# A change to a kernel

A Trainium2 kernel in Tile. Each change is traced through the code before it is run; then its result is given, and at the end why.

## The inputs

From the reference program:

~~~python
D_MODEL = 2048
BATCH = 1
SEQ = 512
DEPTH = 1
DEC_BATCH = 8
DEC_SEQ = 8
PAST_LEN = 2048
PAGE_SIZE = 128
SSM_EXPAND = 2
D_INNER = SSM_EXPAND * D_MODEL
SSM_HEAD_DIM = 64
SSM_HEADS = D_INNER // SSM_HEAD_DIM
SSM_GROUPS = 8
SSM_HPG = SSM_HEADS // SSM_GROUPS
SSM_STATE = 128
CONV_WIDTH = 4
GN = SSM_GROUPS * SSM_STATE
CONV_DIM = D_INNER + 2 * GN
SSD_CHUNK = 128
ATTN_HEAD_DIM = 64
ATTN_Q_HEADS = D_MODEL // ATTN_HEAD_DIM
ATTN_KV_HEADS = ATTN_Q_HEADS // 4
ATTN_REP = ATTN_Q_HEADS // ATTN_KV_HEADS
ATTN_WIDTH = ATTN_Q_HEADS * ATTN_HEAD_DIM
KV_WIDTH = ATTN_KV_HEADS * ATTN_HEAD_DIM
WINDOW = 128
N_BUCKETS = 32
MAX_EXACT = N_BUCKETS // 2
MAX_DISTANCE = WINDOW
RMS_EPS = 1e-6
OFF_Z = 0
OFF_XBC = OFF_Z + D_INNER
OFF_DT = OFF_XBC + CONV_DIM
OFF_Q = OFF_DT + SSM_HEADS
OFF_K = OFF_Q + ATTN_WIDTH
OFF_V = OFF_K + KV_WIDTH
OFF_GA = OFF_V + KV_WIDTH
OFF_MIX_S = OFF_GA + ATTN_WIDTH
OFF_MIX_A = OFF_MIX_S + D_MODEL
IN_COLS = OFF_MIX_A + D_MODEL
def setup_inputs(seed: int = 0) -> dict:
    key = jax.random.key(seed)
    ks = jax.random.split(key, 20)
    f32 = jnp.float32
    w_buf = min(WINDOW, PAST_LEN)
    def nrm(k, shape, scale):
        return scale * jax.random.normal(k, shape, f32)
    dt0 = jnp.exp(jax.random.uniform(ks[10], (DEPTH, SSM_HEADS), f32, math.log(1e-3), math.log(1e-1)))
    return {
        'x_prompt': nrm(ks[0], (BATCH, SEQ, D_MODEL), 1.0),
        'x_sample': nrm(ks[1], (DEC_BATCH, DEC_SEQ, D_MODEL), 1.0),
        'cache_k': nrm(ks[2], (DEPTH, DEC_BATCH, w_buf, ATTN_KV_HEADS, ATTN_HEAD_DIM), 1.0),
        'cache_v': nrm(ks[3], (DEPTH, DEC_BATCH, w_buf, ATTN_KV_HEADS, ATTN_HEAD_DIM), 1.0),
        'state_conv': nrm(ks[4], (DEPTH, DEC_BATCH, CONV_WIDTH - 1, CONV_DIM), 1.0),
        'state_ssm': nrm(ks[5], (DEPTH, DEC_BATCH, SSM_HEADS, SSM_HEAD_DIM, SSM_STATE), 0.1),
        'norm_w': 1.0 + nrm(ks[6], (DEPTH, D_MODEL), 0.02),
        'w_in': nrm(ks[7], (DEPTH, D_MODEL, IN_COLS), D_MODEL ** -0.5),
        'conv_w': nrm(ks[8], (DEPTH, CONV_WIDTH, CONV_DIM), CONV_WIDTH ** -0.5),
        'conv_b': nrm(ks[9], (DEPTH, CONV_DIM), 0.02),
        'dt_bias': dt0 + jnp.log(-jnp.expm1(-dt0)),
        'a_log': jnp.log(jax.random.uniform(ks[11], (DEPTH, SSM_HEADS), f32, 1.0, 16.0)),
        'd_skip': 1.0 + nrm(ks[12], (DEPTH, SSM_HEADS), 0.1),
        'ssm_norm_w': 1.0 + nrm(ks[13], (DEPTH, D_INNER), 0.02),
        'w_ssm_branch': nrm(ks[14], (DEPTH, D_INNER, D_MODEL), D_INNER ** -0.5),
        'attn_sinks': nrm(ks[15], (DEPTH, ATTN_Q_HEADS), 0.5),
        'w_attn_branch': nrm(ks[16], (DEPTH, ATTN_WIDTH, D_MODEL), ATTN_WIDTH ** -0.5),
        'w_out': nrm(ks[17], (DEPTH, D_MODEL, D_MODEL), D_MODEL ** -0.5),
        'rel_bias': nrm(ks[18], (N_BUCKETS, ATTN_Q_HEADS), 0.5),
        'final_norm_w': 1.0 + nrm(ks[19], (D_MODEL,), 0.02),
    }
def setup_inputs(seed=0):
    import zlib
    import numpy as np
    out = dict(_drawn_inputs(seed))
    spreads = {}
    factors = {'ssm_norm_w': 49.551,
     'attn_sinks': 200.0,
     'rel_bias': 28.746,
     'final_norm_w': 24.633,
     'w_attn_branch': 3.425}
    for name, (base, spread) in spreads.items():
        noise = np.random.default_rng([zlib.crc32(name.encode()), seed]).standard_normal(out[name].shape)
        drawn = base * np.exp(spread * noise) if base else spread * noise
        out[name] = __import__('jax').numpy.asarray(drawn.astype(out[name].dtype))
    for name, factor in factors.items():
        out[name] = (out[name] * factor).astype(out[name].dtype)
    return out
~~~

## The kernel

This version passes the check below. Parts that the changes do not touch are left out, as marked.

~~~python
import math
from contextlib import ExitStack
import numpy as np
import concourse.bass as bass
import concourse.tile as tile
from concourse import mybir
from concourse._compat import with_exitstack
F32 = mybir.dt.float32
F32R = mybir.dt.float32r
AF = mybir.ActivationFunctionType
ALU = mybir.AluOpType
PSUM = bass.MemoryType.PSUM
P = 128
D = 2048
KT = D // P
NP_TOK = 512
NB = 8
NQ = 8
NS = NB * NQ
T = NP_TOK + NS
TH = T // 2
DI = 4096
H = 64
G = 8
CONV = 6144
HEADS = 32
KVW = 512
WIN = 128
EPS = 1e-6
NEG = -1e30
OFF_XBC = DI
OFF_DT = OFF_XBC + CONV
OFF_Q = OFF_DT + H
OFF_K = OFF_Q + D
OFF_V = OFF_K + KVW
OFF_GA = OFF_V + KVW
OFF_MS = OFF_GA + D
OFF_MA = OFF_MS + D
BL = 383
N_A = 40
FIRST = 6
MIXES = (2, 2, 3, 6)
MIXES_S = (1, 1, 1, 1, 1, 1, 1, 1)
N_E = 14
N_C = 18
N_K = 18
def AP(t, off, dims):
    return bass.AP(t.tensor, t.offset + off, [list(d) for d in dims])
class Weights:
    def __init__(self, nc, pool):
        self.nc, self.pool = nc, pool
    def load(self, src):
        raw = self.pool.tile([P, 8, P], F32, tag="raw", name="raw", bufs=2)
        self.nc.sync.dma_start(out=raw, in_=src)
        return raw
    def split(self, raw, pin=lambda ins: ins):
        nc = self.nc
        wh = self.pool.tile([P, 8, P], F32R, tag="wh", name="wh")
        wl = self.pool.tile([P, 8, P], F32R, tag="wl", name="wl")
        pin(nc.scalar.activation(wh, raw, AF.Copy))
        pin(nc.vector.tensor_tensor(out=wl, in0=raw, in1=wh, op=ALU.subtract))
        return wh, wl
@with_exitstack
def hybrid(ctx, tc, x_prompt, x_sample, cache_k, cache_v, state_conv, state_ssm, norm_w, w_in, conv_w,
# ... lines 65 to 69 left out
    ten, vec, act, pool, sync = nc.tensor, nc.vector, nc.scalar, nc.gpsimd, nc.sync
    dram = ctx.enter_context(tc.tile_pool(name="dram", bufs=1, space=bass.MemoryType.DRAM))
    pers = ctx.enter_context(tc.tile_pool(name="pers", bufs=1))
    wp = ctx.enter_context(tc.tile_pool(name="wp", bufs=3))
    acts = ctx.enter_context(tc.tile_pool(name="acts", bufs=1))
    pb = ctx.enter_context(tc.tile_pool(name="pb", bufs=4, space=PSUM))
    ms = ExitStack()
    pm = ms.enter_context(tc.tile_pool(name="pm", bufs=2, space=PSUM))
    W = Weights(nc, wp)
    def act_pair(k):
        return (acts.tile([P, T], F32R, tag=f"ah{k}", name=f"ah{k}"),
                acts.tile([P, T], F32R, tag=f"al{k}", name=f"al{k}"))
    def bank(shape=None):
        return pb.tile(shape or [P, 512], F32, tag="bank", name="bank")
    def scratch(shape, name):
        return dram.tile(shape, F32, tag=name, name=name)
    o_d = scratch([D, T], "o_d")
    y_d = scratch([DI, T], "y_d")
    ms_d = scratch([D, T], "ms_d")
    ma_d = scratch([D, T], "ma_d")
    bias_d = scratch([HEADS * P * BL], "bias_d")
    biass_d = scratch([HEADS * 3056 + 64], "biass_d")
    sink_d = scratch([HEADS, 8], "sink_d")
    z_d = scratch([DI, T], "z_d")
    ga_d = scratch([D, T], "ga_d")
    xb_d = scratch([D // 2, TH], "xb_d")
    oh_d = scratch([HEADS * BL], "oh_d")
    ea_d = scratch([H, T], "ea_d")
    acs_d = scratch([H, T], "acs_d")
    e4_d = scratch([H, 4], "e4_d")
    e8_d = scratch([H, 8], "e8_d")
    def pers_tile(shape, name):
        return pers.tile(shape, F32, tag=name, name=name)
    ident = pers_tile([P, P], "ident")
    tri = pers_tile([P, P], "tri")
    stri = pers_tile([64, 64], "stri")
    own = pers_tile([P, 4], "own")
    prm = pers_tile([P, 272], "prm")
    dsk = pers_tile([P, 32], "dsk")
    eps = pers_tile([P, 1], "eps")
    sinkb = pers_tile([P, HEADS], "sinkb")
    sinks_s = pers_tile([P, 4], "sinks_s")
    dt_n = pers_tile([P, 5, H], "dt_n")
    dtd_n = pers_tile([P, 5, H], "dtd_n")
    acs_n = pers_tile([P, 5, H], "acs_n")
    cd_b = pers_tile([P, H, 4], "cd_b")
    dec_s = pers_tile([P, 32, 8], "dec_s")
    ones = pers.tile([P, P], F32R, tag="ones", name="ones")
    sync.dma_start(out=ident, in_=c_ident)
    act.activation(ones, ident, AF.Identity, bias=1.0, scale=0.0)
    vec.memset(eps, EPS)
    def rsqrt(o, tmp, var, rows, pin=lambda ins: ins):
        pin(act.activation(o[:rows], var[:rows], AF.Sqrt))
        pin(vec.reciprocal(o[:rows], o[:rows]))
        vec.scalar_tensor_tensor(out=tmp[:rows], in0=o[:rows], scalar=var[:rows], in1=o[:rows], op0=ALU.mult,
                                 op1=ALU.mult)
        vec.tensor_scalar(out=tmp[:rows], in0=tmp[:rows], scalar1=-0.5, scalar2=1.5, op0=ALU.mult, op1=ALU.add)
        vec.tensor_tensor(out=o[:rows], in0=o[:rows], in1=tmp[:rows], op=ALU.mult)
    xstk = ExitStack()
    xp = xstk.enter_context(tc.tile_pool(name="xp", bufs=1))
    act.activation(eps, ident[:, 0:1], AF.Sqrt)
    vec.memset(eps, EPS)
    xn, sts = {}, {}
    order = (4, 2, 3, 0, 1)
    raws = []
    for b in order:
        if b in (0, 1):
            c0 = OFF_MA + b * P
            raws.append(W.load(w_in[0][:1024, c0:c0 + P].rearrange("(k p) n -> p k n", p=P)))
        src = x_prompt[0, b * P:(b + 1) * P, :] if b < 4 else x_sample.rearrange("b q d -> (b q) d")
        xt = xp.tile([P if b < 4 else NS, D], F32, tag=f"x{b}", name=f"x{b}")
# ... lines 141 to 143 left out
    pr = [xp.tile([n, P], F32, tag=f"pr{i}", name=f"pr{i}") for i, n in enumerate((P, 112, 32))]
    cw = conv_w[0].rearrange("i (j p) -> (i j) p", p=P)
    nwr = xp.tile([16, P], F32, tag="nwr", name="nwr")
# ... lines 147 to 151 left out
    def squares(b):
        rows = P if b < 4 else NS
        st = xp.tile([P, 8], F32, tag=f"st{b}", name=f"st{b}")
        junk, junk2 = (xp.tile([P, 1024], F32, tag=t_, name=t_) for t_ in ("junk", "junk2"))
        act.activation(junk[:rows], xn[b][:, :1024], AF.Square, accum_out=st[:rows, 0:1])
        act.activation(junk2[:rows], xn[b][:, 1024:], AF.Square, accum_out=st[:rows, 1:2])
        sts[b] = st
    def normed(b, pin=lambda ins: ins):
        rows = P if b < 4 else NS
        xt, st = xn[b], sts[b]
        pin(vec.tensor_tensor(out=st[:rows, 2:3], in0=st[:rows, 0:1], in1=st[:rows, 1:2], op=ALU.add))
        vec.tensor_scalar(out=st[:rows, 3:4], in0=st[:rows, 2:3], scalar1=1.0 / D, scalar2=EPS, op0=ALU.mult,
                          op1=ALU.add)
        rsqrt(st[:, 4:5], st[:, 5:6], st[:, 3:4], rows, pin)
        for eng, lo, hi in ((vec, 0, 256), (vec, 256, 1024), (pool, 1024, D)):
            eng.tensor_scalar(out=xt[:, lo:hi], in0=xt[:, lo:hi], scalar1=st[:rows, 4:5], scalar2=None, op0=ALU.mult)
    pin = tc.keep_in_program_order
    pp = bank()
    nw_t = xp.tile([P, 16], F32, tag="nw_t", name="nw_t")
# ... lines 171 to 182 left out
    hk = [act_pair(k) for k in range(KT)]
    hb = [[[[t[:, j * TH:(j + 1) * TH] for t in hk[8 * i + k]] for k in range(8)] for j in range(2)] for i in range(2)]
    first = []
    def parts_of(dst, src, nw):
        ah, al = dst
        act.activation(ah, src, AF.Identity, scale=nw)
        vec.scalar_tensor_tensor(out=al, in0=src, scalar=nw, in1=ah, op0=ALU.mult, op1=ALU.subtract)
    def to_hx(k, blocks):
        lo = blocks[0] * P if 0 in blocks else 256
        ps = bank()
        for b in blocks:
            n = P if b < 4 else NS
            ten.transpose(ps[:, b * P - lo:b * P - lo + n], xn[b][:, k * P:(k + 1) * P], ident[:n, :n])
        nw = nw_t[:, k:k + 1]
# ... lines 197 to 212 left out
    xstk.close()
    now = {}
    def open_pools(attention):
        stk = now["stack"] = ExitStack()
        if attention:
            cp = kp = stk.enter_context(tc.tile_pool(name="ap", bufs=N_A))
            now["s"] = stk.enter_context(tc.tile_pool(name="as", bufs=3))
        else:
            kp = stk.enter_context(tc.tile_pool(name="kp", bufs=N_K))
            now["r"] = stk.enter_context(tc.tile_pool(name="rp", bufs=2))
            now["s"] = stk.enter_context(tc.tile_pool(name="sp", bufs=3))
            cp = stk.enter_context(tc.tile_pool(name="cp", bufs=N_C))
        now["c"], now["k"], now["kt"] = cp, kp, "c" if attention else "k"
    def cten(name="c", dt=F32):
        return now["c"].tile([P, T], dt, tag="c", name=name)
    def kten(shape, name="k", dt=F32):
        return now["k"].tile(shape, dt, tag=now["kt"], name=name)
    jobs, quick = [], []
    def pump_one(q):
        while q:
            try:
                next(q[0])
                return True
            except StopIteration:
                q.pop(0)
        return False
    pace = {"rate": 8, "at": 0}
    def pump():
        pump_one(quick)
        pace["at"] += pace["rate"]
        while pace["at"] >= 8:
            pace["at"] -= 8
            pump_one(jobs)
    def drain():
        while quick or jobs:
            pump()
    def wait(n):
        for _ in range(n):
            yield
    def run_main(tiles, had=()):
# ... lines 253 to 257 left out
        def prep(n):
            if n < len(flat) and n not in ready:
                i, c = flat[n]
                ready[n] = W.split(W.load(tiles[i][0][c]))
        def step(n, kk, only=(0, 1)):
# ... lines 263 to 265 left out
            if i not in sums:
                sums[i] = pm.tile([P, 2, 512], F32, tag="ps", name="ps")
# ... lines 268 to 291 left out
    def run_pairs(cols, ops, takes, after=None):
        n = len(cols)
        st = [{} for _ in cols]
        def load(p, *names):
            for x in names if p < n else ():
                c, kh = cols[p] + P * (x in ("A21", "A22")), x in ("A12", "A22")
                t_ = (rs if kh else wp).tile([P, 8, P], F32, tag="rs" if kh else "raw", name="raw",
                                             bufs=5 if kh else 2)
                sync.dma_start(out=t_, in_=win[1024 * kh:1024 * kh + 1024, c:c + P].rearrange("(k p) n -> p k n", p=P))
                st[p][x] = t_
        def sum_(p, x):
            if p >= n:
                return
            s_ = st[p]
            if x in ("S1", "S2"):
                s_[x] = rs.tile([P, 8, P], F32, tag="rs", name="raw", bufs=5)
            else:
                s_[x] = s_["A21" if x == "S3" else "S2"]
            a, b, op = {"S1": ("A21", "A22", ALU.add), "S2": ("S1", "A11", ALU.subtract),
                        "S3": ("A11", "A21", ALU.subtract), "S4": ("A12", "S2", ALU.subtract)}[x]
            vec.tensor_tensor(out=s_[x], in0=s_[a], in1=s_[b], op=op)
        def split(p, i):
            if p < n:
                st[p][i] = W.split(st[p][("A11", "S2", "S1", "S3", "A12", "S4", "A22")[i]])
        def etile(name):
            return ev.tile([P, TH], F32, tag="e", name=name)
# ... lines 318 to 320 left out
            def add(o, b):
                vec.tensor_tensor(out=o, in0=ps, in1=b, op=ALU.add)
                return o
# ... lines 324 to 343 left out
        for p in range(n):
            for i in range(7):
# ... lines 346 to 360 left out
                st[p]["ps", i] = p1.tile([P, 512], F32, tag="ps", name="ps") if i < 4 else st[p]["ps", (0, 2, 3)[i - 4]]
# ... lines 362 to 372 left out
    def in_loads(col):
        v = win[:, col:col + P].rearrange("(c k p) n -> c p k n", p=P, k=8)
        return [v[c] for c in range(2)]
    def sq(t):
        return t.rearrange("p (a b) -> p a b", a=2)
    def bias_job():
        rb, parts_ = ev.tile([P, TH], F32, tag="e", name="rb"), []
        pool.dma_start(out=rb[:32, :HEADS], in_=rel_bias)
        for lo, hi in ((0, TH), (TH, BL)):
            o_, b_ = (ev.tile([P, TH], F32, tag="e", name="x")[:32, :hi - lo] for _ in range(2))
            pool.dma_start(out=o_, in_=c_buckets[:, lo:hi])
            pool.dma_start(out=b_, in_=c_band[:, lo:hi])
            parts_.append((lo, hi, o_, b_))
        yield from wait(8)
        pbk = bank()
        for lo, hi, o_, b_ in parts_:
            ten.matmul(pbk[:32, lo:hi], rb[:32, :HEADS], o_, start=True, stop=True)
            vec.tensor_tensor(out=o_, in0=pbk[:32, lo:hi], in1=b_, op=ALU.add)
            pool.dma_start(out=AP(oh_d, lo, [[BL, HEADS], [1, hi - lo]]), in_=o_)
        yield from wait(16)
        pool.dma_start(out=AP(biass_d, 120, [[3056, 32], [383, 8], [1, 143]]),
                       in_=AP(oh_d, 120, [[BL, 32], [0, 8], [1, 143]]))
        for h in range(0, HEADS, 2):
            yield from wait(56)
            tc.keep_in_program_order(pool.dma_start(
                out=AP(bias_d, h * P * BL, [[P * BL, 2], [BL, P], [1, BL]]),
                in_=AP(oh_d, h * BL, [[BL, 2], [0, P], [1, BL]])))
    kT, vnat = [None] * 4, []
    def take_k(i):
        def f(ps):
            kT[i] = cten("kT")
            act.activation(sq(kT[i]), ps[:, :, :TH], AF.Copy)
            quick.append(knat_job(i))
        return f
# ... lines 407 to 421 left out
    def store_kv(out_p, out_s, cache, tp, ts):
        sync.dma_start(out=out_p[0, 0].rearrange("t h d -> t (h d)"), in_=tp)
        for b in range(NB):
            sync.dma_start(out=out_s[0, b, 120:128].rearrange("t h d -> t (h d)"), in_=ts[8 * b:8 * b + 8])
        quick.append(copy_job(out_s, cache))
    def copy_job(out_s, cache):
        for b in range(0, NB, 2):
            tc.keep_in_program_order(pool.dma_start(
                out=out_s[0, b:b + 2, 0:120].rearrange("b t h d -> b (t h d)"),
                in_=cache[0, b:b + 2, 8:128].rearrange("b t h d -> b (t h d)")))
            yield from wait(12)
    def take_v(i):
        def f(ps):
            vt = cten("vT")
            act.activation(sq(vt), ps[:, :, :TH], AF.Copy)
            quick.append(v_job(i, vt))
        return f
# ... lines 439 to 455 left out
    def take_q(m, t):
        def f(ps):
            for u in range(2):
                qs = qT[m, 2 * t + u] = cten("qs", F32R)
                me, other = slice(64 * u, 64 * u + 64), slice(64 - 64 * u, 128 - 64 * u)
                act.activation(sq(qs)[me], ps[me, :, :TH], AF.Copy, scale=0.125)
                vec.scalar_tensor_tensor(out=sq(qs)[other], in0=ps[me, :, :TH], scalar=0.125, in1=sq(qs)[me],
                                         op0=ALU.mult, op1=ALU.subtract)
            q0 = q_s[m, t] = now["s"].tile([P, NS], F32, tag="qs", name="q0", bufs=8)
            act.activation(q0, ps[:, 1, 512 - TH:TH], AF.Copy, scale=0.125)
            if t == 3:
                jobs.append(attn_job(m))
        return f
    def attn_job(m):
# ... lines 470 to 476 left out
        for hf in range(2):
# ... lines 478 to 484 left out
            ks.append((kh, kl))
        yield from wait(4)
        def scores(blk):
            lo = 128 if blk == 0 else 0
            mx = stat(8, "mx")
# ... lines 490 to 509 left out
            vec.tensor_tensor(out=es, in0=sk_, in1=nm, op=ALU.add)
            act.activation(es, es, AF.Exp)
            for h in range(8):
                j, i = divmod(h, 2)
                act.activation(sc[j][:, i, lo:256], sc[j][:, i, lo:256], AF.Exp, bias=nm[:, h:h + 1],
                               accum_out=sm[:, h:h + 1])
            yield from wait(3)
            vec.tensor_tensor(out=sm, in0=sm, in1=es, op=ALU.add)
            vec.reciprocal(sm, sm)
            for h in range(8):
                j, i = divmod(h, 2)
                vec.tensor_scalar(out=sc[j][:, i, lo:256], in0=sc[j][:, i, lo:256], scalar1=sm[:, h:h + 1],
                                  scalar2=None, op0=ALU.mult)
            yield from wait(6)
            pts = {}
            kbs = [1] if blk == 0 else [0, 1]
            for hf in range(2):
                for kb in kbs:
# ... lines 528 to 534 left out
                    yield
            yield from wait(2)
            po = bank()
            for kb in kbs:
                for hf in range(2):
                    col = (2 * m + hf) * 64
                    ten.matmul(po[64 * hf:64 * hf + 64, :], vnat[blk - 1 + kb][:, col:col + 64], pts[hf, kb],
                               start=kb == kbs[0], stop=kb == 1)
                yield
            for h in range(8):
                hf, r = divmod(h, 4)
                act.activation(oT[h // 2][64 * (h % 2):64 * (h % 2) + 64, blk * P:(blk + 1) * P],
                               po[64 * hf:64 * hf + 64, r * P:(r + 1) * P], AF.Copy)
            yield
        for blk in range(4):
            yield from scores(blk)
        ga = [cten("ga") for _ in range(4)]
        for t in range(4):
# ... lines 553 to 559 left out
    def sample_attn(m, oT):
# ... lines 561 to 568 left out
        pool.memset(qb, 0.0)
        yield from wait(4)
        for h in range(8):
            hf = h // 4
            vec.tensor_copy(qb[64 * hf:64 * hf + 64, :, 8 * h:8 * h + 8],
                            q_s[m, h // 2][64 * (h % 2):64 * (h % 2) + 64].rearrange("p (b q) -> p b q", q=8))
        for hb in range(2):
# ... lines 576 to 580 left out
            kcT.append(t_)
            yield from wait(2)
        bs = kten([P, 136], "bs")
        for b2 in range(2):
            sync.dma_start(out=bs[64 * b2:64 * b2 + 64], in_=AP(biass_d, 127 + 8 * 3056 * m, [[382, 64], [1, 136]]))
        mx, nm, es, sm = (stat(8, n) for n in ("mx", "nm", "es", "sm"))
        ss = []
        for i in range(4):
# ... lines 589 to 595 left out
            pool.memset(s_[:, 192:256], 0.0)
            vec.tensor_tensor_reduce(out=s_[:, :136], in0=ps[:, :136], in1=bs, scale=1.0, scalar=-3e38,
                                     op0=ALU.add, op1=ALU.max, accum_out=mx[:, i:i + 1])
            ss.append(s_)
            yield
        sk_ = sinks_s[:, m:m + 1].to_broadcast([P, 4])
        vec.tensor_tensor(out=mx[:, :4], in0=mx[:, :4], in1=sk_, op=ALU.max)
        vec.tensor_scalar(out=nm[:, :4], in0=mx[:, :4], scalar1=-1.0, scalar2=None, op0=ALU.mult)
        vec.tensor_tensor(out=es[:, :4], in0=sk_, in1=nm[:, :4], op=ALU.add)
        act.activation(es[:, :4], es[:, :4], AF.Exp)
        for i in range(4):
            act.activation(ss[i][:, :136], ss[i][:, :136], AF.Exp, bias=nm[:, i:i + 1], accum_out=sm[:, i:i + 1])
        yield
        vec.tensor_tensor(out=sm[:, :4], in0=sm[:, :4], in1=es[:, :4], op=ALU.add)
        vec.reciprocal(sm[:, :4], sm[:, :4])
        pn = []
        for i in range(4):
            vec.tensor_scalar(out=ss[i][:, :136], in0=ss[i][:, :136], scalar1=sm[:, i:i + 1], scalar2=None,
                              op0=ALU.mult)
            t_ = ss[i][:, 192:256]
# ... lines 616 to 619 left out
            pn.append(t_)
        yield from wait(6)
        p1, p2 = bank(), bank()
        for i in range(4):
# ... lines 624 to 627 left out
        vec.tensor_copy(pw[:64], p2[:64])
        yield from wait(2)
        po = bank([P, NB, 64])
        for b in range(NB):
            ten.matmul(po[:, b, :], vc[b // 4][:, b % 4, :], pc[:, 64 * b:64 * b + 64], start=True, stop=False)
            ten.matmul(po[:, b, :], vnat[4][:NS, m * P:(m + 1) * P], pw[:NS, 64 * b:64 * b + 64], start=False,
                       stop=True)
            if b % 4 == 3:
# ... lines 636 to 641 left out
    def take_dt(ps):
        dtT = cten("dtT")
        bt = now["s"].tile([H, 2], F32, tag="bt", name="bt", bufs=1)
        sync.dma_start(out=bt[:, 0:1], in_=dt_bias.rearrange("a h -> h a"))
        sync.dma_start(out=bt[:, 1:2], in_=a_log.rearrange("a h -> h a"))
        act.activation(sq(dtT)[:H], ps[:H, :, :TH], AF.Identity, bias=bt[:, 0:1])
        quick.append(dt_job(dtT, bt))
    def dt_job(dtT, bt):
        x_, s, s2, p_, rst = (t[:H] for t in (dtT, cten("s"), cten("s2"), cten("p"), cten("rst")))
        sync.dma_start(out=rst, in_=c_reset)
        act.activation(s, x_, AF.Abs)
        act.activation(s, s, AF.Exp, scale=-1.0)
        tc.keep_in_program_order(act.activation(bt[:, 1:2], bt[:, 1:2], AF.Exp))
        vec.tensor_scalar(out=p_, in0=s, scalar1=2.0, scalar2=None, op0=ALU.add)
        vec.reciprocal(p_, p_)
        vec.tensor_tensor(out=s, in0=s, in1=p_, op=ALU.mult)
        vec.tensor_tensor(out=s2, in0=s, in1=s, op=ALU.mult)
        vec.tensor_scalar(out=p_, in0=s2, scalar1=2.0 / 17.0, scalar2=None, op0=ALU.mult)
        for n in (15, 13, 11, 9, 7, 5, 3):
            vec.scalar_tensor_tensor(out=p_, in0=p_, scalar=2.0 / n, in1=s2, op0=ALU.add, op1=ALU.mult)
        vec.scalar_tensor_tensor(out=p_, in0=p_, scalar=2.0, in1=s, op0=ALU.add, op1=ALU.mult)
        vec.scalar_tensor_tensor(out=x_, in0=x_, scalar=0.0, in1=p_, op0=ALU.max, op1=ALU.add)
        yield
        vec.tensor_scalar(out=s, in0=x_, scalar1=bt[:, 1:2], scalar2=-1.0, op0=ALU.mult, op1=ALU.mult)
        vec.tensor_tensor_scan(out=s2, data0=rst, data1=s, initial=0.0, op0=ALU.mult, op1=ALU.add)
        sync.dma_start(out=acs_d, in_=s2)
        act.activation(p_, s2, AF.Exp)
        sync.dma_start(out=ea_d, in_=p_)
        e4 = now["s"].tile([H, 4], F32, tag="e4", name="e4", bufs=1)
        e8 = now["s"].tile([H, 8], F32, tag="e8", name="e8", bufs=1)
        vec.tensor_copy(e4, p_[:, 0:512].rearrange("p (c l) -> p c l", l=P)[:, :, P - 1])
        vec.tensor_copy(e8, p_[:, 512:T].rearrange("p (b q) -> p b q", q=8)[:, :, 7])
        sync.dma_start(out=e4_d, in_=e4)
        sync.dma_start(out=e8_d, in_=e8)
        for lo, hi, n in ((0, 512, P), (512, T, 8)):
            v = s2[:, lo:hi].rearrange("p (c l) -> p c l", l=n)
            o = s[:, lo:hi].rearrange("p (c l) -> p c l", l=n)
            vec.tensor_tensor(out=o, in0=v[:, :, n - 1:n].to_broadcast([H, (hi - lo) // n, n]), in1=v,
                              op=ALU.subtract)
        act.activation(s, s, AF.Exp)
        vec.tensor_tensor(out=s, in0=s, in1=x_, op=ALU.mult)
        yield from wait(14)
        for srcT, dst in ((x_, dt_n), (s, dtd_n), (s2, acs_n)):
            ps = bank()
            for b in range(4):
                ten.transpose(ps[:, b * H:(b + 1) * H], srcT[:, b * P:(b + 1) * P], ident[:H, :H])
            ten.transpose(ps[:NS, 4 * H:5 * H], srcT[:, 512:T], ident[:H, :H])
            vec.tensor_copy(dst[:, 0:4, :], ps[:, 0:4 * H].rearrange("p (b h) -> p b h", h=H))
            vec.tensor_copy(dst[:NS, 4, :], ps[:NS, 4 * H:5 * H])
            yield
        sync.dma_start(out=cd_b, in_=AP(e4_d, 0, [[0, P], [1, 4 * H]]))
        eb = kten([P, 512], "eb")
        sync.dma_start(out=eb, in_=AP(e8_d, 0, [[0, P], [1, 8 * H]]))
        for hf in range(2):
            pl = slice(64 * hf, 64 * hf + 64)
            pool.tensor_copy(dec_s[pl], eb[pl].rearrange("p (t h b) -> p t h b", h=2, b=8)[:, :, hf, :])
        yield
    xc = {}
    def take_conv(j):
        def f(ps):
            raw = now["r"].tile([P, 604], F32, tag="raw", name="craw")
            tail = raw[:, 515:603].rearrange("p (b e) -> p b e", e=11)
            hs = now["s"].tile([24, P], F32, tag="hs", name="hs", bufs=2)
            sync.dma_start(out=hs, in_=state_conv[0, :, :, j * P:(j + 1) * P].rearrange("b i c -> (b i) c"))
            pool.memset(raw[:, 0:3], 0.0)
            act.activation(raw[:, 3:3 + TH], ps[:, 0, :TH], AF.Copy)
            act.activation(raw[:, 3 + TH:515], ps[:, 1, :512 - TH], AF.Copy)
            act.activation(tail[:, :, 3:11], ps[:, 1, 512 - TH:TH].rearrange("p (b q) -> p b q", q=8), AF.Copy)
            xc[j] = cten("xc")
            quick.append(conv_job(j, raw, tail, hs))
        return f
    def conv_job(j, raw, tail, hs):
        yield from wait(2)
        pt = bank()
        ten.transpose(pt[:, :24], hs, ident[:24, :24])
        act.activation(tail[:, :, 0:3], pt[:, :24].rearrange("p (b i) -> p b i", i=3), AF.Copy)
        g27 = now["s"].tile([P, 27], F32, tag="g27", name="g27", bufs=2)
        pool.tensor_copy(g27[:, 0:3], raw[:, 512:515])
        pool.tensor_copy(g27[:, 3:27].rearrange("p (b i) -> p b i", i=3), tail[:, :, 8:11])
        acc = now["r"].tile([P, 604], F32, tag="cacc", name="cacc")
        act.activation(acc[:, :600], raw[:, 0:600], AF.Identity, bias=prm[:, 192 + j:193 + j], scale=prm[:, j:j + 1])
        for i in range(1, 4):
            vec.scalar_tensor_tensor(out=acc[:, :600], in0=raw[:, i:i + 600], scalar=prm[:, i * 48 + j:i * 48 + j + 1],
                                     in1=acc[:, :600], op0=ALU.mult, op1=ALU.add)
        act.activation(xc[j][:, :512], acc[:, :512], AF.Silu)
        act.activation(xc[j][:, 512:T].rearrange("p (b q) -> p b q", q=8),
                       acc[:, 515:603].rearrange("p (b e) -> p b e", e=11)[:, :, 0:8], AF.Silu)
        yield from wait(2)
        pt = bank()
        ten.transpose(pt[:27, :P], g27, ident)
        co = now["s"].tile([27, P], F32, tag="co", name="co", bufs=2)
        act.activation(co, pt[:27, :P], AF.Copy)
        sync.dma_start(out=conv_prompt[0, 0, :, j * P:(j + 1) * P], in_=co[0:3])
        sync.dma_start(out=conv_sample[0, :, :, j * P:(j + 1) * P].rearrange("b i c -> (b i) c"), in_=co[3:27])
        yield
    def pairs_mm(po, xl, mt, n):
        rows = xl.shape[0]
        for t in range(4):
            for hf in range(2):
                h = 2 * t + hf
                ten.matmul(po[64 * hf:64 * hf + 64, t, :n], xl[:, h * 64:h * 64 + 64], mt[h // 4][:rows, h % 4, :n],
                           start=True, stop=True)
    def head_rows(t_, ea, g, c0, n):
        for hf in range(2):
            sync.dma_start(out=t_[64 * hf:64 * hf + 64], in_=AP(ea, (8 * g + hf) * T + c0, [[0, 64], [2 * T, 4], [1, n]]))
    def lmat(g, c0, n, blk, rows):
        out = []
        for q in range(2):
            l_ = kten([P, 4, P], "L")
            sync.dma_start(out=l_[:rows, :, :n], in_=AP(acs_d, (8 * g + 4 * q) * T + c0, [[0, rows], [T, 4], [1, n]]))
            for i in range(4):
                h = 8 * g + 4 * q + i
                vec.tensor_scalar(out=l_[:rows, i, :n], in0=l_[:rows, i, :n], scalar1=acs_n[:rows, blk, h:h + 1],
                                  scalar2=0.0, op0=ALU.subtract, op1=ALU.min)
            act.activation(l_[:rows, :, :n], l_[:rows, :, :n], AF.Exp)
            out.append(l_)
        return out
    def mmat(ls, cb, n, rows):
        for l_ in ls:
            vec.tensor_tensor(out=l_[:rows, :, :n], in0=l_[:rows, :, :n],
                              in1=cb.unsqueeze(1).to_broadcast([rows, 4, n]), op=ALU.mult)
    def ssd_job(g):
        xs = [xc[4 * g + t] for t in range(4)]
        bT, cT = xc[32 + g], xc[40 + g]
        ls = lmat(g, 0, P, 0, P)
        yield from wait(6)
        ps = bank([P, 4, P])
        for c in range(4):
            ten.matmul(ps[:, c, :], bT[:, c * P:(c + 1) * P], cT[:, c * P:(c + 1) * P], start=True, stop=True)
        cb = kten([P, 4, P], "cb")
        vec.tensor_tensor(out=cb, in0=ps, in1=tri.unsqueeze(1).to_broadcast([P, 4, P]), op=ALU.mult)
        yield
        ps = bank([P, 4, P])
        for c in range(4):
            ten.transpose(ps[:, c, :], bT[:, c * P:(c + 1) * P], ident)
        bh, bl = (kten([P, 4, P], n, F32R) for n in ("bh", "bl"))
        act.activation(bh, ps, AF.Copy)
        vec.tensor_tensor(out=bl, in0=ps, in1=bh, op=ALU.subtract)
        yield from wait(3)
        st = None
        for c in range(4):
            cs = slice(c * P, (c + 1) * P)
# ... lines 784 to 786 left out
            xd, xe = kten([P, 512], "xd"), kten([P, 512], "xe")
            for o_, w_ in ((xe, dtd_n), (xd, dt_n)):
                vec.tensor_tensor(out=o_.rearrange("p (h d) -> p h d", d=64), in0=px.rearrange("p (h d) -> p h d", d=64),
                                  in1=w_[:, c, 8 * g:8 * g + 8].unsqueeze(2).to_broadcast([P, 8, 64]), op=ALU.mult)
            xh, xl = (kten([P, 512], n, F32R) for n in ("xh", "xl"))
            act.activation(xh, xe, AF.Copy)
            pool.tensor_tensor(out=xl, in0=xe, in1=xh, op=ALU.subtract)
            yield
            mmat(ls, cb[:, c, :], P, P)
            if c:
                ea = kten([P, 4, P], "ea")
                head_rows(ea, ea_d, g, c * P, P)
                po = bank([P, 4, P])
                for t in range(4):
                    ten.matmul(po[:, t, :], st[:, t * P:(t + 1) * P], cT[:, cs], start=True, stop=True)
            yield from wait(3)
            ps = bank()
            for i, (x_, y_) in enumerate(((bh, xh), (bl, xh), (bh, xl))):
                ten.matmul(ps, x_[:, c, :], y_, start=i == 0, stop=i == 2)
            sn = kten([P, 512], "st")
            if c:
                vec.tensor_tensor(out=sn.rearrange("p (h d) -> p h d", d=64), in0=st.rearrange("p (h d) -> p h d", d=64),
                                  in1=cd_b[:, 8 * g:8 * g + 8, c:c + 1].to_broadcast([P, 8, 64]), op=ALU.mult)
                vec.tensor_tensor(out=sn, in0=ps, in1=sn, op=ALU.add)
            else:
                act.activation(sn, ps, AF.Copy)
            st = sn
            yield from wait(2)
            pd = bank([P, 4, P])
            pairs_mm(pd, xd, ls, P)
# ... lines 817 to 824 left out
            for t in range(4):
                vec.scalar_tensor_tensor(out=xs[t][:, cs], in0=xs[t][:, cs], scalar=dsk[:, 4 * g + t:4 * g + t + 1],
                                         in1=src[:, t, :], op0=ALU.mult, op1=ALU.add)
            yield from wait(2)
        ps = bank([P, 4, P])
        for t in range(4):
# ... lines 831 to 833 left out
        sync.dma_start(out=ssm_prompt[0, 0, 8 * g:8 * g + 8].rearrange("(t h) p n -> (h p) t n", h=2), in_=so)
        yield from wait(2)
        zs = [cten("zs") for _ in range(4)]
        for t in range(4):
            sync.dma_start(out=zs[t], in_=z_d[(4 * g + t) * P:(4 * g + t + 1) * P, :])
        yield from ssd_sample(g, xs, bT, cT)
        tot = cten("tot")
        sqr = cten("sqr")
        for t in range(4):
            vec.tensor_tensor(out=xs[t], in0=xs[t], in1=zs[t], op=ALU.mult)
            dst = tot if t == 0 else sqr
            pool.tensor_tensor(out=dst, in0=xs[t], in1=xs[t], op=ALU.mult)
            if t:
                pool.tensor_tensor(out=tot, in0=tot, in1=sqr, op=ALU.add)
            yield from wait(3)
        th = cten("th", F32R)
        tl = cten("tl", F32R)
        act.activation(th, tot, AF.Copy)
        pool.tensor_tensor(out=tl, in0=tot, in1=th, op=ALU.subtract)
        yield from wait(8)
        for s in range(2):
            ps = bank()
            for i, t_ in enumerate((th, tl)):
                ten.matmul(ps[:, :TH], ones, t_[:, s * TH:(s + 1) * TH], start=i == 0, stop=i == 1)
            act.activation(sqr[:, s * TH:(s + 1) * TH], ps[:, :TH], AF.Sqrt, bias=eps, scale=1.0 / 512)
        vec.reciprocal(sqr, sqr)
        yield
        for t in range(4):
            j = 4 * g + t
            vec.scalar_tensor_tensor(out=xs[t], in0=xs[t], scalar=prm[:, 240 + j:241 + j], in1=sqr, op0=ALU.mult,
                                     op1=ALU.mult)
            sync.dma_start(out=y_d[j * P:(j + 1) * P, :], in_=xs[t])
        yield
    def parts(dst, src, q, high, low):
        for c in high:
            act.activation(dst[32 * c:32 * c + 32], src, AF.Copy)
        for c in low:
            vec.tensor_tensor(out=dst[32 * c:32 * c + 32], in0=src, in1=dst[32 * q:32 * q + 32], op=ALU.subtract)
    def ssd_sample(g, xs, bT, cT):
        bs_, cs_ = bT[:, 512:T], cT[:, 512:T]
        ls = lmat(g, 512, NS, 4, NS)
        sview = state_ssm[0].rearrange("b h p n -> b (h p) n")
        oview = ssm_sample[0].rearrange("b h p n -> b (h p) n")
        def state_load(b):
            s_ = kten([P, 4, P], "s0")
            sync.dma_start(out=s_, in_=sview[b, 512 * g:512 * g + 512].rearrange("(t p) n -> p t n", p=P))
            return s_
        nxt = [state_load(0), state_load(1)]
        ps = bank()
        ten.matmul(ps[:NS, :NS], bs_, cs_, start=True, stop=True)
        ten.transpose(ps[:NS, P:2 * P], bs_, ident)
        cb = now["s"].tile([NS, NS], F32, tag="cbs", name="cbs", bufs=1)
        vec.tensor_tensor(out=cb, in0=ps[:NS, :NS], in1=stri, op=ALU.mult)
        bb = []
        for q in range(2):
            bq = now["s"].tile([P, P], F32R, tag=f"bq{q}", name="bq", bufs=1)
            parts(bq, ps[32 * q:32 * q + 32, P:2 * P], q, (q, q + 2), (1 - q, 3 - q))
            t_ = kten([P, 4, P], "bb", F32R)
            pool.tensor_tensor(out=t_, in0=bq.unsqueeze(1).to_broadcast([P, 4, P]),
                               in1=own.unsqueeze(2).to_broadcast([P, 4, P]), op=ALU.mult)
            bb.append(t_)
        cpad = kten([P, NB, 32], "cpad")
# ... lines 896 to 899 left out
        for t in range(4):
            ten.transpose(px[:NS, t * P:(t + 1) * P], xs[t][:, 512:T], ident)
        xd, xe = kten([P, 512], "xd"), kten([P, 512], "xe")
        for o_, w_ in ((xe, dtd_n), (xd, dt_n)):
            vec.tensor_tensor(out=o_[:NS].rearrange("p (h d) -> p h d", d=64),
                              in0=px[:NS].rearrange("p (h d) -> p h d", d=64),
                              in1=w_[:NS, 4, 8 * g:8 * g + 8].unsqueeze(2).to_broadcast([NS, 8, 64]), op=ALU.mult)
        xr = []
        for q in range(2):
            x_ = kten([P, 512], "xr", F32R)
            parts(x_, xe[32 * q:32 * q + 32], q, (0, 1), (2, 3))
            xr.append(x_)
        mmat(ls, cb, NS, NS)
        yield from wait(2)
        ea = kten([P, 4, NS], "eas")
        head_rows(ea, ea_d, g, 512, NS)
        for hb in range(2):
            pyo = bank()
# ... lines 918 to 953 left out
            act.activation(yo, pyo, AF.Copy)
            yield from wait(2)
            ps = bank([P, 4, P])
            for t in range(4):
# ... lines 958 to 963 left out
        pd = bank([P, 4, P])
        pairs_mm(pd, xd[:NS], ls, NS)
        vec.tensor_tensor(out=ea, in0=pd[:, :, :NS], in1=ea, op=ALU.add)
        for t in range(4):
            vec.scalar_tensor_tensor(out=xs[t][:, 512:T], in0=xs[t][:, 512:T],
                                     scalar=dsk[:, 4 * g + t:4 * g + t + 1], in1=ea[:, t, :], op0=ALU.mult,
                                     op1=ALU.add)
        yield
    def take_mix(dst, n):
        def f(ps):
            t_ = cten("mix")
            act.activation(sq(t_), ps[:, :, :TH], AF.Sigmoid)
            sync.dma_start(out=dst[n * P:(n + 1) * P, :], in_=t_)
        return f
    def m_in(col, take):
        return (in_loads(col), hx, take)
    def gate_out(func, dst, n):
        def f(j, src, t_):
            act.activation(t_, src, func)
            act.dma_start(out=dst[n * P:(n + 1) * P, j * TH:(j + 1) * TH], in_=t_)
        return f
    def by_halves(f):
        def g(ps):
            for j in range(2):
                f(j, ps[:, j, :TH], ev.tile([P, TH], F32, tag="e", name="o"))
        return g
    def m_q(m):
        return [m_in(OFF_Q + (4 * m + t) * P, take_q(m, t)) for t in range(4)]
    hx = [[[hb[k // 8][j][k % 8][part] for j in range(2)] for part in range(2)] for k in range(KT)]
    stk = ExitStack()
    tx, rs, ev = (stk.enter_context(tc.tile_pool(name=n_, bufs=b_, reuse_waits="tile"))
# ... lines 995 to 997 left out
    def tpair(tag):
        return [tx.tile([P, TH], F32R, tag=tag + c, name=tag + c) for c in "hl"]
    def split_half(dst, src):
        act.activation(dst[0], src, AF.Copy)
        vec.tensor_tensor(out=dst[1], in0=src, in1=dst[0], op=ALU.subtract)
        return dst
    def sums_job():
        yield from wait(36)
        for k in range(8):
            x = {}
            for i, j in ((0, 0), (0, 1), (1, 1), (1, 0)):
                x[i, j] = ev.tile([P, TH], F32, tag="e", name="x")
                vec.tensor_tensor(out=x[i, j], in0=hb[i][j][k][0], in1=hb[i][j][k][1], op=ALU.add)
            pool.dma_start(out=xb_d[k * P:(k + 1) * P, :], in_=x[0, 1])
            for o_, a, b in (((0, 0), (0, 1), (0, 0)), ((0, 1), (1, 1), (0, 1)), ((1, 1), (1, 1), (0, 0)),
                             ((1, 0), (1, 0), (1, 1))):
                vec.tensor_tensor(out=x[o_], in0=x[a], in1=x[b], op=ALU.subtract)
                yield
            t1.append(x[0, 0])
# ... lines 1017 to 1026 left out
    p1 = ms.enter_context(tc.tile_pool(name="p1", bufs=4, space=PSUM, reuse_waits="tile"))
    cols, takes = [], []
    for off, dst, m in ((OFF_GA, ga_d, D // P), (0, z_d, DI // P)):
# ... lines 1030 to 1033 left out
    def b12_again(i):
        if i == 1:
            for k in range(8):
                back.append(ev.tile([P, TH], F32, tag="e", name="x"))
                sync.dma_start(out=back[k], in_=xb_d[k * P:(k + 1) * P, :])
        elif i == 2:
            for k in range(8):
                split_half(b12[k], back[k])
# ... lines 1042 to 1045 left out
    pm = ctx.enter_context(tc.tile_pool(name="pm", bufs=2, space=PSUM, reuse_waits="tile"))
    open_pools(True)
    def stat(n, name):
        return now["s"].tile([P, n], F32, tag=name, name=name)
# ... lines 1050 to 1058 left out
    sk = now["s"].tile([HEADS, 1], F32, tag="sk", name="sk", bufs=1)
    pool.dma_start(out=sk, in_=sinks.rearrange("a h -> h a"))
    sk8 = now["s"].tile([HEADS, 8], F32, tag="sk8", name="sk8", bufs=1)
# ... lines 1062 to 1077 left out
    def last_x(g):
        f = take_conv(4 * g + 3)
        def h(ps):
            f(ps)
            jobs.append(ssd_job(g))
        return h
# ... lines 1084 to 1092 left out
    def load_act(src, k, make=None):
        stg = make("stg") if make else gp.tile([P, T], F32, tag="stg", name="stg")
        sync.dma_start(out=stg, in_=src[k * P:(k + 1) * P, :])
        return stg
    def split_acts(loads, spans=((0, TH), (TH, T))):
        out = []
        for k, get in enumerate(loads):
            stg = get()
            ah, al = act_pair(k)
            act.activation(ah, stg, AF.Copy)
            vec.tensor_tensor(out=al, in0=stg, in1=ah, op=ALU.subtract)
            out.append([[t_[:, lo:hi] for lo, hi in spans] for t_ in (ah, al)])
        return out
    early = {}
    def stage_job():
        for k in range(8):
            early[k] = load_act(o_d, k, cten)
            yield
    def staged_job(f):
        def h(ps):
            f(ps)
            quick.append(stage_job())
        return h
# ... lines 1116 to 1121 left out
    res = {}
    def rows_of(lo, hi, xp_, xs_):
        return xp_[0, lo:hi, :] if lo < NP_TOK else xs_.rearrange("b q d -> (b q) d")
    def res_job(pool_, which):
        for b in which:
            lo, hi = toks[b]
            res[b] = pool_.tile([hi - lo, D], F32, tag=f"res{b}", name=f"res{b}")
        for b in which:
            for q in range(2):
                qs = slice(1024 * q, 1024 * q + 1024)
                sync.dma_start(out=res[b][:, qs], in_=rows_of(*toks[b], x_prompt, x_sample)[:, qs])
                yield from wait(8)
    oa = split_acts(staged)
    now["stack"].close()
    xq = ctx.enter_context(tc.tile_pool(name="xq", bufs=1))
    fw = xq.tile([P, D], F32, tag="fw", name="fw")
    fin = ExitStack()
    gp = fin.enter_context(tc.tile_pool(name="gp", bufs=4))
    mp = fin.enter_context(tc.tile_pool(name="mp", bufs=1))
    def w_loads(w, r0, col):
        v = w[r0:r0 + D, col:col + P].rearrange("(c k p) n -> c p k n", p=P, k=8)
        return [v[c] for c in range(2)]
    mrg = [mp.tile([P, T], F32, tag=f"mrg{n}", name=f"mrg{n}") for n in range(KT)]
    def gate(src, n, add):
        def f(ps):
            sg = gp.tile([P, T], F32, tag="sg", name="sg")
            sync.dma_start(out=sg, in_=src[n * P:(n + 1) * P, :])
            if not add:
                vec.tensor_tensor(out=sq(mrg[n]), in0=ps[:, :, :TH], in1=sq(sg), op=ALU.mult)
            else:
                vec.tensor_tensor(out=sq(sg), in0=ps[:, :, :TH], in1=sq(sg), op=ALU.mult)
                vec.tensor_tensor(out=mrg[n], in0=mrg[n], in1=sg, op=ALU.add)
        return f
# ... lines 1155 to 1164 left out
        vec.tensor_tensor(out=al, in0=mrg[k], in1=ah, op=ALU.subtract)
        ma.append([[[t_[:, lo:hi]] for lo, hi in spans] for t_ in (ah, al)])
    fin.close()
    ep = ctx.enter_context(tc.tile_pool(name="ep", bufs=1))
    e2 = ctx.enter_context(tc.tile_pool(name="e2", bufs=2))
    quick.append(res_job(ep, (3, 4)))
    fss = ep.tile([P, 5, 8], F32, tag="fss", name="fss")
    vec.memset(fss, 1.0)
    def take_out(s, n):
        def f(ps):
            w_ = spans[s][1] - spans[s][0]
            t_ = e2.tile([P, w_], F32, tag="ot", name="ot")
            act.activation(t_, ps[:, 0, :w_], AF.Copy)
            quick.append(out_job(s, n, t_))
        return f
    def out_job(s, n, t_):
# ... lines 1181 to 1183 left out
        for i, (b, rows, lo) in enumerate(mine):
            ten.transpose(p1[:rows, i * P:(i + 1) * P], t_[:, lo:lo + rows], ident)
        cs = slice(n * P, (n + 1) * P)
        for i, (b, rows, lo) in enumerate(mine):
# ... lines 1188 to 1193 left out
        for i, (b, rows, lo) in enumerate(mine):
            junk = e2.tile([P, 512], F32, tag="junk", name="junk")
# ... lines 1196 to 1205 left out
        var, o, tmp = (e2.tile([P, m], F32, tag=t_ + str(m), name=t_, bufs=1) for t_ in ("fvar", "finv", "ftmp"))
        vec.tensor_reduce(out=var, in_=fss[:, mine[0][0]:mine[0][0] + m, 0:7], axis=mybir.AxisListType.X, op=ALU.add)
        vec.tensor_scalar(out=var, in0=var, scalar1=1.0 / D, scalar2=EPS, op0=ALU.mult, op1=ALU.add)
        act.activation(o, var, AF.Sqrt)
        vec.reciprocal(o, o)
        vec.tensor_tensor(out=tmp, in0=o, in1=o, op=ALU.mult)
        vec.scalar_tensor_tensor(out=tmp, in0=tmp, scalar=-0.5, in1=var, op0=ALU.mult, op1=ALU.mult)
        vec.scalar_tensor_tensor(out=o, in0=tmp, scalar=1.5, in1=o, op0=ALU.add, op1=ALU.mult)
        jobs.append(store_job(mine, o, s))
    def store_job(mine, o, s):
        yield from wait(32 * (1 - s))
        for i, (b, rows, lo) in enumerate(mine):
            dst = rows_of(*toks[b], y_prompt, y_sample)
            for q, (c0, c1) in enumerate(((0, 512), (512, 1024), (1024, D))):
                x_ = res[b][:, c0:c1]
                if q % 2 == 0:
                    vec.tensor_scalar(out=x_, in0=x_, scalar1=o[:rows, i:i + 1], scalar2=None, op0=ALU.mult)
                else:
                    act.activation(x_, x_, AF.Copy, scale=o[:rows, i:i + 1])
                pin(sync.dma_start(out=dst[:, c0:c1], in_=x_))
                yield from wait(20 * (1 - s))
    run_main([(w_loads(w_out[0], 0, n * P), [[a[s] for a in k] for k in ma], take_out(s, n)) for s in range(2) for n in range(KT)])
    drain()
_INS = ['x_prompt', 'x_sample', 'cache_k', 'cache_v', 'state_conv', 'state_ssm', 'norm_w', 'w_in', 'conv_w',
        'conv_b', 'dt_bias', 'a_log', 'd_skip', 'ssm_norm_w', 'w_ssm_branch', 'attn_sinks', 'w_attn_branch',
        'w_out', 'rel_bias', 'final_norm_w']
_OUTS = [(1, 512, 2048), (8, 8, 2048), (1, 1, 128, 8, 64), (1, 1, 128, 8, 64), (1, 1, 3, 6144),
# ... lines 1233 to 1254 left out
def kernel(**inputs):
# ... lines 1256 to 1262 left out
    for name, a in given.items():
        arrays[f"in_{name}_dram"] = a
        args.append(nc.dram_tensor(f"in_{name}_dram", a.shape, mybir.dt.from_np(a.dtype), kind="ExternalInput").ap())
    for i, shape in enumerate(_OUTS):
        args.append(nc.dram_tensor(f"out_{i}_dram", shape, F32, kind="ExternalOutput").ap())
# ... lines 1268 to 1272 left out
~~~

## The check

Each version is built for the chip and then run in the instruction-level simulator with its race detector on. The run must end, and the outputs must be finite and agree with the reference within bounds. A version can fail by a data race, a semaphore race, a deadlock, NaN or inf, wrong values, a read of memory that it has not written, or a refusal by the build. The simulator fills memory that was never written with NaN and refuses most reads of bytes that still belong to an earlier tile. Tile gives a tile its slot at its first write; tiles of one tag take their slots in the order in which the code first writes them, while other ready work may be reordered; a deadlock over slots is found when the kernel is built. The race detector takes semaphore waits and drains, with what follows from them, as order. Queue order serves between TensorE's matmuls and transposes, except in the row-tile case below; on another engine it does not order a compute instruction's write after an earlier compute instruction's read, whatever the distance. It also counts as data races, when nothing orders them, two engines on one PSUM bank and 32-partition quadrant, reads included; two matmuls from different row tiles of one tiling mode into one bank and quadrant; and two Pool instructions in which different Q7 cores both read or both write the same 16 partitions, the cores being counted from each operand's start partition. A wait on an engine's compute instruction covers its earlier compute instructions. Most reads of SBUF or PSUM bytes last written under another tensor's name are refused, padding included.

## Change 1, to the kernel above

~~~diff
--- before.py
+++ after.py
@@ -749,17 +749,16 @@
         for q in range(2):
             l_ = kten([P, 4, P], "L")
             sync.dma_start(out=l_[:rows, :, :n], in_=AP(acs_d, (8 * g + 4 * q) * T + c0, [[0, rows], [T, 4], [1, n]]))
-            for i in range(4):
-                h = 8 * g + 4 * q + i
-                vec.tensor_scalar(out=l_[:rows, i, :n], in0=l_[:rows, i, :n], scalar1=acs_n[:rows, blk, h:h + 1],
-                                  scalar2=0.0, op0=ALU.subtract, op1=ALU.min)
+            h = 8 * g + 4 * q
+            vec.tensor_tensor(out=l_[:rows, :, :n], in0=l_[:rows, :, :n],
+                              in1=acs_n[:rows, blk, h:h + 4].unsqueeze(2).to_broadcast([rows, 4, n]), op=ALU.subtract)
             act.activation(l_[:rows, :, :n], l_[:rows, :, :n], AF.Exp)
             out.append(l_)
         return out
     def mmat(ls, cb, n, rows):
         for l_ in ls:
-            vec.tensor_tensor(out=l_[:rows, :, :n], in0=l_[:rows, :, :n],
-                              in1=cb.unsqueeze(1).to_broadcast([rows, 4, n]), op=ALU.mult)
+            vec.scalar_tensor_tensor(out=l_[:rows, :, :n], in0=l_[:rows, :, :n], scalar=1.0,
+                                     in1=cb.unsqueeze(1).to_broadcast([rows, 4, n]), op0=ALU.min, op1=ALU.mult)
     def ssd_job(g):
         xs = [xc[4 * g + t] for t in range(4)]
         bT, cT = xc[32 + g], xc[40 + g]
~~~

### Trace

1. The diff, hunk by hunk.
 - `lmat`: four `vec.tensor_scalar` calls (subtract `acs_n`, then `min` with 0.0) become one `vec.tensor_tensor` subtract over `l_[:rows, :, :n]` with `acs_n[:rows, blk, h:h + 4]` broadcast along the last dimension. Tag "L" in the `kten` pool is unchanged. The Exp on `act` now reads an unclamped difference.
 - `mmat`: `tensor_tensor` mult becomes `scalar_tensor_tensor`, `min` with 1.0, then mult by `cb`. No PSUM bank, tag or DMA changes.

2. Are the new indices and shapes right? `h = 8 * g + 4 * q`. At g=0, q=0 the slice is 0:4. At g=3, q=1 it is 28:32. At g=7, q=1 it is 60:64, the end of `acs_n` `[P, 5, H]` with H=64. Slot i of `l_` is loaded from row `8 * g + 4 * q + i` of `acs_d` (stride T), so head i meets column h+i, as in the removed loop. `unsqueeze(2).to_broadcast([rows, 4, n])` gives `[128, 4, 128]` for the prompt and `[64, 4, 64]` for the sample, equal to output and in0. Indices close.

3. Are the operands legal? Both VectorE inputs of the subtract are SBUF and start at partition 0. In `mmat`, `l_` and `cb` also start at partition 0, and 1.0 is an immediate. The Trainium skill's quadrant-hang condition needs two SBUF inputs starting in different quadrants, which neither instruction has. Both remain fp32 with one output. Step-0 source reads are only repeats of a source. Legality closes.

4. Who writes `acs_n` before the new read? `vec.tensor_copy(dst[:, 0:4, :], ...)` writes all 128 rows of blocks 0 to 3, and `vec.tensor_copy(dst[:NS, 4, :], ...)` writes 64 rows of block 4. The sample call has `rows=NS`, so rows 64 to 127 of block 4 are not touched. The read uses the same tensor name, and Tile tracks its dependencies. In the removed loop these bytes were a pointer scalar; now they are a tensor input, still a recorded read. Ordering closes: DMA into `l_`, subtract, Exp and `mmat` all access the same tile.

5. Does the algebra survive the move of the clamp? Exp is monotone and exp(0)=1, so min(exp(d), 1) equals exp(min(d, 0)) in exact arithmetic. For l ≥ s the difference is at most 0 and the new min changes nothing beyond rounding. For l < s, `cb` was multiplied by `tri`, so a finite factor is removed. If the factor is +inf, min gives 1 before the multiply, avoiding inf·0. So wrong output values do not follow from this.

6. How large is the argument of Exp now? Partition is s, the free index is l, and the value is acs[l] − acs[s]. `dt_job` forms s = x·exp(a_log)·(−1) and scans it, so acs falls within a chunk. At l=0, s=127 the difference is +A times the sum of 127 dt values. A is drawn from 1 to 16. The bias inverts softplus for dt0 between 0.001 and 0.1, so it lies between about −6.9 and −2.25. The projection adds roughly unit normal noise: the row is normalised, `w_in` has scale D^-0.5, and neither is among the scaled factors.

7. With bias −2.25, mean softplus is about 0.15, so 127 tokens sum to about 19. The fp32 exponential overflows near 88.7, passed once A exceeds about 4.7. For dt0 near 0.06, the sum is about 12 and A near 7.5 suffices. Of 64 heads several have dt0 above 0.06, and about half of those have a large enough A. One such head reaches differences of 150 to 300. So `act.activation(l_[:rows, :, :n], l_[:rows, :, :n], AF.Exp)` writes +inf in the lower-left corner of prompt chunks, the first already through `lmat(g, 0, P, 0, P)`.

8. Is the sample block affected? The scan's `c_reset` is taken to restart each 8-token sequence, as the end gathers for n=8 indicate. Sums of 8 tokens reach about 20 for A=16, normally far below 88. This place stays finite.

9. The later-chunk `lmat` calls lie in left-out lines of `ssd_job`; the verdict does not need them, since chunk 0 already overflows.

10. Forecast: races, slots, legality and final values close. The certain, data-driven event is inf written by Exp before `mmat` clamps it, a non-finite value on the way. The remaining doubt is whether the simulator stops on an intermediate inf that is later clamped to 1 and masked; if it does not, the outputs should agree. The expected first failure is a non-finite value at the Exp in `lmat`.

Verdict before the run: it produces NaN or inf (chance of passing: 24 in 100).

### Result

The version produced NaN or inf.

~~~text
NonfiniteError: dt.float32@L_14622_set:[[512, 128], [1, 512]]_acted has 374 nonfinite elements, 0.5706787109375%
~~~

## Trying a fix

Steps 6 and 7 found it: `L_14622` is the `[P, 4, P]` tile that `lmat` hands to Exp, and 374 of its 128 × 512 elements, 0.57 per cent, overflowed. The exponent needs a finite upper bound before Exp; `mmat` clamps too late.

~~~diff
--- before.py
+++ after.py
@@ -753,4 +753,5 @@
             vec.tensor_tensor(out=l_[:rows, :, :n], in0=l_[:rows, :, :n],
                               in1=acs_n[:rows, blk, h:h + 4].unsqueeze(2).to_broadcast([rows, 4, n]), op=ALU.subtract)
+            vec.tensor_scalar(out=l_[:rows, :, :n], in0=l_[:rows, :, :n], scalar1=80.0, scalar2=None, op0=ALU.min)
             act.activation(l_[:rows, :, :n], l_[:rows, :, :n], AF.Exp)
             out.append(l_)
~~~

Exp now sees at most 80 and writes at most about 5.5e34, which is finite in fp32; `mmat` still reduces factors above 1 to 1 before the mask. The bound covers prompt and sample, adds one instruction per tile in place of three removed, and adds no tile or DMA. The remaining doubt is a second fault in the new broadcasts that the overflow hid, which seems unlikely. Chance of passing: 93 in 100.

The patched version passed the check.

The pass confirms that bounding the argument before `AF.Exp` cures the overflow; it was not run on a chip. The bound of 80.0 was not tested against others. The patch keeps the single broadcast subtract and the clamp in `mmat`. `lmat` now issues two VectorE instructions per tile, where the kernel before the change issued four and change 1 issued one, and each tile is clamped twice.

## Why change 1 failed

The deciding rule is that this check refuses a nonfinite value when an activation writes it, even where a later instruction would remove it; it comes from the message, which names a tile after an `_acted` step and not an output. Before the change, `scalar2=0.0, op0=ALU.subtract, op1=ALU.min` protected these lines: no element reached Exp above 0, in the masked corner either.

On a chip (not run) the harm is likely none: the later min turns inf into 1 before the mask multiplies, so the printed arithmetic gives finite results.

The trace in hindsight. Steps 5 to 7 decided it. Recounted: `28:32` and `60:64` hold; 88.7 / 19 gives about 4.7, and 88.7 / 12 about 7.4; about 7 of 64 heads have dt0 above 0.06. Step 1 is false in one word: "L" is the tile's name, while `kten` gives the tag as `tag=now["kt"]`. Nothing follows from it, since the change leaves that call alone.

Step 7's head sums are estimates. Its "150 to 300" is not shown by the reported tile: 374 is near the 27-deep corner count 27 · 28 / 2 = 378, which, if it came from one head with steady dt, means a range near 112. Step 8 assumed the contents of `c_reset`, step 5 those of `tri`, and step 9 rested on left-out `ssd_job` lines. Step 5's "For l ≥ s the difference is at most 0" holds within a prompt chunk. It is too wide for the sample block: if the scan restarts every 8 tokens, as step 8 takes it, the first token of a later sequence against the last token of an earlier one gives a positive difference. Nothing follows from it, since the factor is 1 there with the clamp on either side of a finite Exp. The result settles step 10's doubt: an intermediate inf stops the run even though it is clamped later. The patched version passed with the subtract and the clamp in `mmat` left as the change wrote them, so neither hid a second fault that this check finds.

To carry over. When a clamp is moved from before an exponential to after it, make sure that the exponent stays below the overflow point on every element computed, masked ones included, because this check rejects a nonfinite intermediate even if a later min would remove it.
